# A change to a kernel

A Trainium2 kernel in Tile. Each change is traced through the code before it is run; then its result is given, and at the end why.

## The inputs

From the reference program:

~~~python
D_MODEL = 1024
BATCH = 1
SEQ = 128
DEPTH = 1
DEC_BATCH = 1
DEC_SEQ = 1024
PAST_LEN = 128
GRID_W = 64
MIX_WIDTH = D_MODEL
LRU_WIDTH = MIX_WIDTH // 2
LRU_BLOCKS = 8
LRU_BLOCK_W = LRU_WIDTH // LRU_BLOCKS
LRU_CONV_WIDTH = 4
LRU_CONV_PAD_LEFT = 2
LRU_C = 8.0
RET_WIDTH = MIX_WIDTH - LRU_WIDTH
RET_HEADS = 4
RET_HEAD_DIM = RET_WIDTH // RET_HEADS
RET_CHUNK = 128
IN_WIDTH = 2 * LRU_WIDTH + 4 * RET_WIDTH
FFN_HIDDEN = ((8 * D_MODEL // 3 + 127) // 128) * 128
FFN_CONV_WIDTH = 3
N_MOD = 6
EPS = 1e-6
kernel_name = 'hymba_rglru_retention_convffn_dit_step'
~~~

The reference program's inputs, by name, type and shape:

~~~text
x_prompt: float32 [1, 128, 1024]
x_sample: float32 [1, 1024, 1024]
state_lru_fw: float32 [1, 1, 512]
state_lru_bw: float32 [1, 1, 512]
state_ret_fw: float32 [1, 1, 4, 128, 128]
state_ret_bw: float32 [1, 1, 4, 128, 128]
c: float32 [1, 1024]
c_ctx: float32 [1024]
norm1_w: float32 [1, 1024]
w_mod: float32 [1, 1024, 6144]
b_mod: float32 [1, 6144]
w_in: float32 [1, 1024, 3072]
lru_conv_w: float32 [1, 4, 512]
lru_conv_b: float32 [1, 512]
lru_wa_fw: float32 [1, 8, 64, 64]
lru_ba_fw: float32 [1, 512]
lru_wx_fw: float32 [1, 8, 64, 64]
lru_bx_fw: float32 [1, 512]
lru_lambda_fw: float32 [1, 512]
lru_wa_bw: float32 [1, 8, 64, 64]
lru_ba_bw: float32 [1, 512]
lru_wx_bw: float32 [1, 8, 64, 64]
lru_bx_bw: float32 [1, 512]
lru_lambda_bw: float32 [1, 512]
ret_decay_fw: float32 [1, 4]
ret_decay_bw: float32 [1, 4]
ret_gn_w: float32 [1, 512]
w_out: float32 [1, 1024, 1024]
norm2_w: float32 [1, 1024]
ffn_w_gate: float32 [1, 1024, 2816]
ffn_w_up: float32 [1, 1024, 2816]
ffn_conv_w: float32 [1, 3, 3, 2816]
ffn_conv_b: float32 [1, 2816]
ffn_w_down: float32 [1, 2816, 1024]
final_norm_w: float32 [1024]
~~~

## The kernel

This version passes the check below. Lines that stand in the diff are not repeated here, as marked.

~~~python
import numpy as np
import concourse.bass as bass
import concourse.tile as tile
# ... lines 4 to 9 stand in the diff
D = 1024
T = 1152
NB = 3
BW = 384
NT = 9
KD = 8
LW = 512
FH = 2816
NF = 22
# ... lines 19 to 26 stand in the diff
    def __call__(self):
        self.i += 1
        return self.v[self.i % len(self.v)]
def body(tc, I, O):
    nc = tc.nc
    V, S, G, PE, Q = nc.vector, nc.scalar, nc.gpsimd, nc.tensor, nc.sync
    from contextlib import ExitStack
    ctx = ExitStack()
    with ctx:
        cp_ = ctx.enter_context(tc.tile_pool(name="cst", bufs=1))
        wp = ctx.enter_context(tc.tile_pool(name="wp", bufs=1))
        hp = ctx.enter_context(tc.tile_pool(name="hp", bufs=16))
        pp = ctx.enter_context(tc.tile_pool(name="pp", bufs=1, space=bass.MemoryType.PSUM))
        dp = ctx.enter_context(tc.tile_pool(name="dp", bufs=1, space=bass.MemoryType.DRAM))
        ps = pp.tile([128, 8, 512], F32, name="ps")
        ysc = dp.tile([NT, KD, 128, 128], F32, name="ysc")
        x2sc = dp.tile([NT, 128, D], F32, name="x2sc")
        rvec = dp.tile([2, 4, 128], F32, name="rvec")
        tvec = dp.tile([4, 256], F32, name="tvec")
        mrow = dp.tile([2, 2, D], F32, name="mrow")
        def new(n):
# ... lines 48 to 61 stand in the diff
            return wp.tile([128, 1024], F32R, name="wh", tag="wh", bufs=3)
        def wl():
            return wp.tile([128, 1024], F32R, name="wl", tag="wl", bufs=3)
        def ht_(n=U, dt=F32R, name="h"):
            return hp.tile([128, n], dt, name=name, tag="h")
        pj = tc.tile_pool(name="pj", bufs=1)
        pq = pj.__enter__()
        def u_(name, n=U, dt=F32):
            return pq.tile([128, n], dt, name=name, tag="u", bufs=16)
        def t_(name, n, bufs):
            return pq.tile([128, n], F32, name=name, tag=name, bufs=bufs)
        def pc(o, n=1):
            return par[:, o:o + n]
        hh = [ht_(name="hh") for _ in range(KD)]
        hl = [ht_(name="hl") for _ in range(KD)]
        def b3(v):
            return v.rearrange("p (b n) -> p b n", b=NB)
        def psg(b0):
            return ps[:, b0:b0 + NB, 0:BW]
        gb = Rot([0, 3])
# ... lines 82 to 172 stand in the diff
        na, y, s, s2, p = (sm[:, 16 * i:16 * i + 16] for i in range(1, 6))
        V.tensor_scalar(na, lamdec, -1.0, None, MUL)
        V.tensor_tensor(na, na, lamdec, ALU.min)
        G.tensor_tensor(y, ecol[:, 0:16], na, ALU.pow)
        V.tensor_scalar(s, y, 2.0, None, ADD)
        V.reciprocal(s, s)
        V.tensor_tensor(s, s, y, MUL)
        V.tensor_tensor(s2, s, s, MUL)
        V.tensor_scalar(p, s2, 1.0 / 15.0, None, MUL)
        for n in (13, 11, 9, 7, 5, 3):
            V.scalar_tensor_tensor(p, p, 1.0 / n, s2, ADD, MUL)
        V.scalar_tensor_tensor(p, p, 1.0, s, ADD, MUL)
        V.tensor_scalar(na, lamdec, -1.0, 0.0, MUL, ALU.max)
        V.scalar_tensor_tensor(p, p, 2.0, na, MUL, ADD)
        V.tensor_scalar(negsp, p[:, 0:8], -8.0, None, MUL)
        V.tensor_scalar(halfsp, p[:, 0:8], 4.0, None, MUL)
        ne = pc(P_NE, 28).rearrange("p (i h) -> p i h", h=4)
        rc = rcol.rearrange("p (i h) -> p i h", h=4)
        V.scalar_tensor_tensor(rc[:, 0:3], ne[:, 0:3], -1.0, p[:, None, 8:12].to_broadcast([128, 3, 4]), MUL, MUL)
        V.scalar_tensor_tensor(rc[:, 3:7], ne[:, 3:7], -1.0, p[:, None, 12:16].to_broadcast([128, 4, 4]), MUL, MUL)
        G.tensor_tensor(rcol, ecol, rcol, ALU.pow)
        vec = sm[:, 0:16]
        V.tensor_scalar(vec[:, 0:4], rcol[:, 4:8], pc(P_DL), None, ADD)
        V.tensor_copy(vec[:, 4:8], rcol[:, 12:16])
        V.tensor_copy(vec[:, 8:12], rcol[:, 0:4])
# ... lines 198 to 246 stand in the diff
                    V.scalar_tensor_tensor(xc[:, s:e], lx[:, s + j - 2:e + j - 2], cw[j], xc[:, s:e], MUL, ADD)
            xh, xl = u_("xh", dt=F32R), u_("xl", dt=F32R)
            S.activation(xh, xc, AF.Copy)
            V.tensor_tensor(xl, xc, xh.bitcast(F32), SUB)
            gw = [a.rearrange("p (g m) -> p g m", m=128) for a in wgt]
            def gate(i, dst):
                g = gb()
                gemm_T(g, (gw[0][:, i, :], gw[1][:, i, :]), [xh], [xl])
                S.activation(b3(dst), psg(g), AF.Sigmoid, bias=pc(P_GB + 4 * i + c))
            bufs = []
            for d in range(2):
# ... lines 258 to 267 stand in the diff
                ns, hs = negsp[:, 4 * d + c:4 * d + c + 1], halfsp[:, 4 * d + c:4 * d + c + 1]
                h0 = pc(P_H0 + 4 * d + c)
                S.activation(Tt, P, AF.Tanh, scale=hs)
                S.activation(P, P, AF.Exp, scale=ns)
                V.tensor_tensor(Qq, Qq, xc, MUL)
                V.scalar_tensor_tensor(Tt, P, 1.0, Tt, ADD, MUL)
                V.scalar_tensor_tensor(P, Tt, 2.0, Tt, SUB, MUL)
                S.activation(P, P, AF.Sqrt, scale=-1.0)
                V.tensor_scalar(Tt, Tt, -1.0, 1.0, MUL, ADD)
                V.tensor_tensor(Qq, Qq, P, MUL)
                if d == 0:
                    V.tensor_tensor_scan(P[:, 0:128], Tt[:, 0:128], Qq[:, 0:128], 0.0, MUL, ADD)
                    V.tensor_tensor_scan(P[:, 128:], Tt[:, 128:], Qq[:, 128:], h0, MUL, ADD)
                    V.tensor_copy(nlru[:, c:c + 1], P[:, 0:1])
                else:
                    V.tensor_tensor_scan(P[:, 0:128][:, ::-1], Tt[:, 0:128][:, ::-1], Qq[:, 0:128][:, ::-1],
                                         0.0, MUL, ADD)
                    V.tensor_tensor_scan(P[:, 128:][:, ::-1], Tt[:, 128:][:, ::-1], Qq[:, 128:][:, ::-1],
                                         h0, MUL, ADD)
                    V.tensor_copy(nlru[:, 4 + c:5 + c], P[:, 127:128])
            Pf, Pb = bufs[0][0], bufs[1][0]
            V.tensor_tensor(Pf, Pf, Pb, ADD)
# ... lines 290 to 304 stand in the diff
            for i in range(2):
                Q.dma_start(msk[:, 128 * (i + 1):128 * (i + 2)], rvec[i, h:h + 1].to_broadcast([128, 128]))
            mT, hf, hb = (msk[:, i * 128:(i + 1) * 128] for i in range(3))
            bc = lambda a: a[:, None, :].to_broadcast([128, 3, 128])
            tf, tb = rcol[:, 4 + h:5 + h], rcol[:, 20 + h:21 + h]
            gf, gbk = rcol[:, 8 + h:9 + h], rcol[:, 24 + h:25 + h]
            SB = RSB.rearrange("p (c e) -> p c e", e=128)
            Q.dma_start(SB[:, 7], I["sret"][1, h])
            sf = t_("sf", 128, 2)
            Q.dma_start(sf, I["sret"][0, h])
            tl = lambda v, t: v[:, t * 128:(t + 1) * 128]
            for blk in (2, 1, 0):
                b = sbk()
                for i in range(3):
                    PE.transpose(ps[:, b, i * 128:(i + 1) * 128], tl(RK, 3 * blk + i), ident)
                kb = t_("kb", BW, 2)
                S.activation(kb, ps[:, b, 0:BW], AF.Copy, scale=tb)
                S.activation(RKF[:, blk * BW:(blk + 1) * BW], ps[:, b, 0:BW], AF.Copy, scale=tf)
                b = sbk()
                for i in range(3):
                    PE.transpose(ps[:, b, i * 128:(i + 1) * 128], tl(RV, 3 * blk + i), ident)
                S.activation(RVN[:, blk * BW:(blk + 1) * BW], ps[:, b, 0:BW], AF.Copy)
                for t in (3 * blk + 2, 3 * blk + 1, 3 * blk):
                    c = t - 1
                    if c == 0:
                        continue
                    b = sbk()
                    mm(ps[:, b, 0:128], tl(kb, t % 3), tl(RVN, t), True, True)
                    if c > 0:
                        V.scalar_tensor_tensor(SB[:, c - 1], SB[:, c], gbk, ps[:, b, 0:128], MUL, ADD)
                    else:
                        so = t_("so", 128, 1)
                        V.tensor_copy(so, ps[:, b, 0:128])
                        Q.dma_start(O["nret_bw"][h], so)
            for blk in range(3):
                b = sbk()
                for i in range(3):
                    t = 3 * blk + i
                    mm(ps[:, b, i * 128:(i + 1) * 128], tl(RK, t), tl(RQ, t), True, True)
                am, qf, qb = t_("am", BW, 1), t_("qf", BW, 1), t_("qb", BW, 1)
                r3 = lambda v: v.rearrange("p (c n) -> p c n", n=128)
                V.tensor_tensor(r3(am), r3(ps[:, b, 0:BW]), bc(mT[:, ::-1]), MUL)
                qs = RQ[:, blk * BW:(blk + 1) * BW]
                V.tensor_tensor(r3(qf), r3(qs), bc(hf), MUL)
                V.tensor_tensor(r3(qb), r3(qs), bc(hb), MUL)
                bo = sbk()
                bk = None
                for i in range(3):
                    t = 3 * blk + i
                    c = t - 1
                    o = ps[:, bo, i * 128:(i + 1) * 128]
                    mm(o, tl(am, i), tl(RVN, t), True, c < 0)
                    if c >= 0:
                        mm(o, tl(qb, i), SB[:, c], False, False)
                        mm(o, tl(qf, i), sf, False, True)
                    if c == 7:
                        continue
                    if bk is None:
                        bk = sbk()
                    kv = ps[:, bk, i * 128:(i + 1) * 128]
                    mm(kv, tl(RKF, t), tl(RVN, t), True, True)
                    if c >= 0:
                        s_new = t_("sf", 128, 2)
                        V.scalar_tensor_tensor(s_new, sf, gf, kv, MUL, ADD)
                        sf = s_new
                    else:
# ... lines 371 to 377 stand in the diff
                    st = bnst[:, 6 * i:6 * i + 6]
                    V.bn_stats(st, ps[:, bo, i * 128:(i + 1) * 128])
                    V.bn_aggr(bnag[:, 2 * i:2 * i + 2], st)
                var, rstd = gsc[:, 0:3], gsc[:, 3:6]
                V.tensor_scalar(var, ag[:, :, 1], EPS, None, ADD)
                G.tensor_tensor(rstd, var, mh[:, 0:3], ALU.pow)
                for i in range(3):
                    V.tensor_scalar(tl(on, i), ps[:, bo, i * 128:(i + 1) * 128], bnag[:, 2 * i:2 * i + 1],
                                    rstd[:, i:i + 1], SUB, MUL)
                b = sbk()
# ... lines 388 to 408 stand in the diff
        h2 = [fp.tile([128, KD, U], F32R, name="h2%d" % i) for i in range(2)]
        h2h, h2l = ([v[:, k, :] for k in range(KD)] for v in h2)
        woh = [ht_(D, name="woh") for _ in range(KD)]
        wol = [ht_(D, name="wol") for _ in range(KD)]
        g1 = fp.tile([128, 2048], F32, name="g1", tag="g")
        Y = {}
        def y_load(t, part):
            if part == 0:
                Y[t] = (wr(), wh(), wl())
            y, h, l = Y[t]
            sl = slice(0, 768) if part == 0 else slice(768, 1024)
            ks = slice(0, 6) if part == 0 else slice(6, 8)
            Q.dma_start(y[:, sl].rearrange("p (k i) -> p k i", i=128), ysc[t, ks].rearrange("k p i -> p k i"))
            S.activation(h[:, sl], y[:, sl], AF.Copy)
            V.tensor_tensor(l[:, sl], y[:, sl], h[:, sl].bitcast(F32), SUB)
        def wo_prep(k):
            raw = wr()
            Q.dma_start(raw, I["wout"][k])
            S.activation(woh[k], raw, AF.Copy)
            V.tensor_tensor(wol[k], raw, woh[k].bitcast(F32), SUB)
        def nat(pair, xh, xl, w_h, w_l, first, last):
            for h in range(2):
                for i, (a, w) in enumerate(((xh, w_h), (xh, w_l), (xl, w_h))):
                    mm(ps[:, pair + h, :], a, w[:, h * 512:(h + 1) * 512], first and i == 0, last and i == 2)
        def y_mm(t, k, pair):
            _, h, l = Y[t]
            sl = slice(k * 128, (k + 1) * 128)
            nat(pair, h[:, sl], l[:, sl], woh[k], wol[k], k == 0, k == KD - 1)
        def post(t, pair):
            xv = wr()
            Q.dma_start(xv, I["x"][t * 128:(t + 1) * 128])
            tm = fp.tile([128, D], F32, name="tm", tag="tm", bufs=2)
            c = 0 if t == 0 else 1
            V.tensor_tensor(tm.rearrange("p (h n) -> p h n", h=2), ps[:, pair:pair + 2, :],
                            g1[:, c * D:(c + 1) * D].rearrange("p (h n) -> p h n", h=2), MUL)
            V.tensor_tensor(xv, xv, tm, ADD)
            Q.dma_start(x2sc[t], xv)
            ss, rs = stat[:, t:t + 1], stat[:, 16 + t:17 + t]
            S.activation(tm, xv, AF.Square, accum_out=ss)
            V.tensor_scalar(ss, ss, 1.0 / D, EPS, MUL, ADD)
            G.tensor_tensor(rs, ss, mh[:, 0:1], ALU.pow)
            V.tensor_scalar(tm, xv, rs, None, MUL)
            ht = fp.tile([128, KD, 128], F32, name="ht", tag="ht")
            for q in range(2):
                b = sbk()
                for i in range(4):
                    k = 4 * q + i
                    PE.transpose(ps[:, b, i * 128:(i + 1) * 128], tm[:, k * 128:(k + 1) * 128], ident)
                for i in range(4):
                    k = 4 * q + i
                    S.activation(ht[:, k], ps[:, b, i * 128:(i + 1) * 128], AF.Identity,
                                 bias=Bc2[:, 8 * c + k:8 * c + k + 1], scale=Ac2[:, 8 * c + k:8 * c + k + 1])
            w = [v[:, :, t * 128:(t + 1) * 128] for v in h2]
            V.tensor_copy(w[0], ht)
            V.tensor_tensor(w[1], ht, w[0].bitcast(F32), SUB)
        pr = Rot([0, 2, 4])
        for c in range(2):
            Q.dma_start(g1[:, c * D:(c + 1) * D], mrow[0, c:c + 1].to_broadcast([128, D]))
        pairs = {}
        for t in range(3):
            pairs[t] = pr()
            y_load(t, 0)
        for k in range(6):
            wo_prep(k)
            for t in range(3):
                y_mm(t, k, pairs[t])
        wo_prep(6)
        wo_prep(7)
        for t in range(3):
            y_load(t, 1)
            for k in (6, 7):
                y_mm(t, k, pairs[t])
            post(t, pairs[t])
        for t in range(3, NT):
            p_ = pr()
            y_load(t, 0)
            y_load(t, 1)
            for k in range(KD):
                y_mm(t, k, p_)
            post(t, p_)
        acc = [ht_(D, F32, "acc") for t in range(NT)]
# ... lines 490 to 496 stand in the diff
            g = gb()
            gemm_T(g, w, h2h, h2l)
            S.activation(b3(cva), psg(g), AF.Identity, bias=pc(P_FB + n), scale=pc(P_FW + 9 * n + 4))
            S.activation(b3(gr), psg(g), AF.Copy)
            gs, cs = rs3(gr), rs3(cva)
            for j in range(9):
                dr, dc = j // 3 - 1, j % 3 - 1
                if dr == 0 and dc == 0:
                    continue
                wt = pc(P_FW + 9 * n + j)
                rl, rh, cl, ch = max(0, -dr), 16 - max(0, dr), max(0, -dc), 64 - max(0, dc)
                o = cs[:, rl:rh, cl:ch]
                V.scalar_tensor_tensor(o, gs[:, rl + dr:rh + dr, cl + dc:ch + dc], wt, o, MUL, ADD)
                if dr == 0:
                    o = cva[:, max(0, -dc):128 - max(0, dc)]
                    V.scalar_tensor_tensor(o, gr[:, max(0, dc):128 - max(0, -dc)], wt, o, MUL, ADD)
            S.activation(cva, cva, AF.Gelu_apprx_tanh)
        def ffn_up(n):
            cva = cvs[n % 2]
            w = prep(I["wffn"][n, 1])
            g = gb()
            gemm_T(g, w, h2h, h2l)
            V.tensor_tensor(b3(cva), b3(cva), psg(g), MUL)
            ah, al = A[n % 2]
            S.activation(ah, cva, AF.Copy)
            V.tensor_tensor(al, cva, ah.bitcast(F32), SUB)
            return ah, al
        pf = Rot([6, 0])
        AA = {}
        def down_mm(t, pair, n, w, first, last):
            ah, al = AA[n]
            sl = slice(t * 128, (t + 1) * 128)
            nat(pair, ah[:, sl], al[:, sl], w[0], w[1], first, last)
        def hv(v):
            return v.rearrange("p (h n) -> p h n", h=2)
        def ffn_down(n):
            w = prep(I["wdown"][n])
            for t in range(NT):
                pair = pf()
                down_mm(t, pair, n, w, True, True)
                if n == 0:
                    V.tensor_copy(hv(acc[t]), ps[:, pair:pair + 2, :])
                else:
                    V.tensor_tensor(hv(acc[t]), hv(acc[t]), ps[:, pair:pair + 2, :], ADD)
        ffn_gate(0)
        for n in range(NF):
# ... lines 543 to 553 stand in the diff
            if 0 < n < NF - 1:
                ffn_down(n - 1)
        fnw = fp.tile([128, D], F32, name="fnw", tag="tm", bufs=2)
        Q.dma_start(fnw, I["fnw"].to_broadcast([128, D]))
        for t in range(NT):
            c = 0 if t == 0 else 1
            x2 = wr()
            Q.dma_start(x2, x2sc[t])
            V.tensor_tensor(acc[t], acc[t], g2[:, c * D:(c + 1) * D], MUL)
            V.tensor_tensor(acc[t], acc[t], x2, ADD)
        wa, wb = prep(I["wdown"][NF - 2]), prep(I["wdown"][NF - 1])
        for t in range(NT):
            c = 0 if t == 0 else 1
            pair = pf()
            down_mm(t, pair, NF - 2, wa, True, False)
            down_mm(t, pair, NF - 1, wb, False, True)
            tm = wr()
            V.tensor_tensor(hv(tm), ps[:, pair:pair + 2, :], hv(g2[:, c * D:(c + 1) * D]), MUL)
            V.tensor_tensor(acc[t], acc[t], tm, ADD)
            ss, rs = stat[:, t:t + 1], stat[:, 16 + t:17 + t]
            S.activation(tm, acc[t], AF.Square, accum_out=ss)
            V.tensor_scalar(ss, ss, 1.0 / D, EPS, MUL, ADD)
            G.tensor_tensor(rs, ss, mh[:, 0:1], ALU.pow)
            V.scalar_tensor_tensor(acc[t], acc[t], rs, fnw, MUL, MUL)
            Q.dma_start(O["yp"] if t == 0 else O["ys"][(t - 1) * 128:t * 128], acc[t])
_OUTS = {"yp": (128, D), "ys": (1024, D), "nlru": (128, 8), "nret_fw": (4, 128, 128), "nret_bw": (4, 128, 128)}
def _pack(inputs):
    f = {k: np.asarray(v, dtype=np.asarray(v).dtype) for k, v in inputs.items()}
    col = lambda a, n: np.asarray(a).reshape(n, 128).T
    d = {}
    d["x"] = np.concatenate([f["x_prompt"][0], f["x_sample"][0]], 0)
    par = np.zeros((128, NP), np.float32)
    def put(o, a):
        par[:, o:o + a.shape[1]] = a
    put(P_N1, col(f["norm1_w"][0], 8))
    put(P_N2, col(f["norm2_w"][0], 8))
    put(P_CW, col(f["lru_conv_w"][0], 16))
    put(P_CB, col(f["lru_conv_b"][0], 4))
    for i, n in enumerate(("lru_ba_fw", "lru_bx_fw", "lru_ba_bw", "lru_bx_bw")):
        put(P_GB + 4 * i, col(f[n][0], 4))
    for i, s in enumerate(("fw", "bw")):
        put(P_LAM + 4 * i, col(f["lru_lambda_" + s][0], 4))
        put(P_H0 + 4 * i, col(f["state_lru_" + s][0, 0], 4))
    put(P_GN, col(f["ret_gn_w"][0], 4))
    bm = f["b_mod"][0].reshape(6, D)
    for i, m in enumerate((1, 0, 3, 4)):
        put(P_BM + 8 * i, col(bm[m], 8))
    put(P_FW, f["ffn_conv_w"][0].reshape(9, NF, 128).transpose(2, 1, 0).reshape(128, 9 * NF))
    put(P_FB, col(f["ffn_conv_b"][0], NF))
    p = np.arange(128, dtype=np.float32)
# ... lines 604 to 618 stand in the diff
    for i, n in enumerate(("lru_wa_fw", "lru_wx_fw", "lru_wa_bw", "lru_wx_bw")):
        for b in range(8):
            s = 64 * (b % 2)
            wg[b // 2, s:s + 64, i, s:s + 64] = f[n][0, b]
    d["wgate"] = wg.reshape(4, 128, 512)
    d["sret"] = np.stack([f["state_ret_fw"][0, 0], f["state_ret_bw"][0, 0]])
    d["wout"] = f["w_out"][0].reshape(2, 4, 128, D).transpose(1, 0, 2, 3).reshape(8, 128, D)
    g, u = (f[n][0].reshape(8, 128, NF, 128).transpose(2, 1, 0, 3).reshape(NF, 128, 1024)
            for n in ("ffn_w_gate", "ffn_w_up"))
    d["wffn"] = np.stack([g, u], 1)
    d["wdown"] = f["ffn_w_down"][0].reshape(NF, 128, D)
    d["fnw"] = f["final_norm_w"].reshape(1, D)
    return {k: np.ascontiguousarray(v) for k, v in d.items()}
def kernel(**inputs):
    import concourse.bacc as bacc
    from concourse.bass_utils import run_bass_kernel_spmd
    arrays = _pack(inputs)
    nc = bacc.Bacc("TRN2", target_bir_lowering=False, num_devices=1)
    I = {n: nc.dram_tensor("in_" + n, a.shape, mybir.dt.from_np(a.dtype), kind="ExternalInput").ap()
         for n, a in arrays.items()}
    O = {n: nc.dram_tensor("out_" + n, s, F32, kind="ExternalOutput").ap() for n, s in _OUTS.items()}
    with tile.TileContext(nc) as tc:
        body(tc, I, O)
    r = run_bass_kernel_spmd(nc, [{"in_" + n: a for n, a in arrays.items()}], core_ids=[0]).results[0]
    o = {n: np.asarray(r["out_" + n]) for n in _OUTS}
    nl = o["nlru"].reshape(128, 2, 4).transpose(1, 2, 0).reshape(2, 1, 1, LW)
    return (o["yp"][None], o["ys"][None], np.ascontiguousarray(nl[0]), np.ascontiguousarray(nl[1]),
            o["nret_fw"][None, None], o["nret_bw"][None, None])
~~~

## The check

Each version is built for the chip and then run in the instruction-level simulator with its race detector on. The run must end, and the outputs must be finite and agree with the reference within bounds. A version can fail by a data race, a semaphore race, a deadlock, NaN or inf, wrong values, a read of memory that it has not written, or a refusal by the build. The simulator fills memory that was never written with NaN and refuses most reads of bytes that still belong to an earlier tile. Tile gives a tile its slot at its first write; tiles of one tag take their slots in the order in which the code first writes them, while other ready work may be reordered; a deadlock over slots is found when the kernel is built. The race detector takes semaphore waits and drains, with what follows from them, as order. Queue order serves between TensorE's matmuls and transposes, except in the row-tile case below; on another engine it does not order a compute instruction's write after an earlier compute instruction's read, whatever the distance. It also counts as data races, when nothing orders them, two engines on one PSUM bank and 32-partition quadrant, reads included; two matmuls from different row tiles of one tiling mode into one bank and quadrant; and two Pool instructions in which different Q7 cores both read or both write the same 16 partitions, the cores being counted from each operand's start partition. A wait on an engine's compute instruction covers its earlier compute instructions. Most reads of SBUF or PSUM bytes last written under another tensor's name are refused, padding included.

## Change 1, to the kernel above

~~~diff
--- before.py
+++ after.py
@@ -4,6 +4,7 @@
 from concourse import mybir
 F32 = mybir.dt.float32
 F32R = mybir.dt.float32r
+BF16 = mybir.dt.bfloat16
 AF = mybir.ActivationFunctionType
 ALU = mybir.AluOpType
 MUL, ADD, SUB = ALU.mult, ALU.add, ALU.subtract
@@ -19,8 +20,8 @@
 EPS = 1e-6
 U = T
 P_N1, P_N2, P_CW, P_CB, P_GB, P_LAM, P_H0, P_GN = 0, 8, 16, 32, 36, 52, 60, 68
-P_BM, P_FW, P_FB, P_NE, P_DL, P_C = 72, 104, 302, 324, 352, 353
-NP = 369
+P_BM, P_FW, P_FB, P_NE, P_DL, P_C, P_BG = 72, 104, 302, 324, 352, 353, 369
+NP = 385
 class Rot:
     def __init__(self, views):
         self.v, self.i = views, -1
@@ -48,14 +49,12 @@
             uid[0] += 1
             return cp_.tile([128, n], F32, name="c%d" % uid[0])
         uid = [0]
-        ident, ones, par = new(128), new(128), new(NP)
+        ident, par = new(128), new(NP)
         silu_c, Ac1, Bc1, Ac2, Bc2 = (new(16) for _ in range(5))
-        sm = new(16 * 6)
         rcol, ecol = new(28), new(28)
         negsp, halfsp = new(8), new(8)
         stat, mh = new(32), new(8)
-        nlru, sel = new(8), new(4)
-        selA, selB = sel[:, 0:2], sel[:, 2:4]
+        nlru, b1c, gcol = new(8), new(16), new(16)
         def wr():
             return wp.tile([128, 1024], F32, name="wr", tag="wr", bufs=4)
         def wh():
@@ -82,91 +81,132 @@
         sbk = Rot([6, 7])
         def mm(out, l, r, start, stop):
             PE.matmul(out, l, r, start=start, stop=stop, skip_group_check=True)
-        def prep(src, n=1024):
-            raw, h, l = wr()[:, :n], wh()[:, :n], wl()[:, :n]
-            with tc.high_priority(offset=prep_off[0]):
+        def prep(src, n=1024, hl=None):
+            with tc.high_priority(offset=PREP):
+                raw, h, l = wr()[:, :n], *((wh()[:, :n], wl()[:, :n]) if hl is None else hl)
                 Q.dma_start(raw, src)
                 S.activation(h, raw, AF.Copy)
                 V.tensor_tensor(l, raw, h.bitcast(F32), SUB)
             return h, l
-        prep_off = [0]
-        def gemm_T(b0, w, xh, xl):
+        def gemm_T(b0, w, xh, xl, blks=(0, 1, 2), ks=None):
             h, l = (a.rearrange("p (k m) -> p k m", m=128) for a in w)
             nk = len(xh)
-            for k in range(nk):
+            for k in ks or range(nk):
                 for i, (a, x) in enumerate(((h, xh), (h, xl), (l, xh))):
-                    for b in range(NB):
-                        mm(ps[:, b0 + b, :BW], a[:, k, :], x[k][:, b * BW:(b + 1) * BW],
+                    for j, b in enumerate(blks):
+                        mm(ps[:, b0 + j, :BW], a[:, k, :], x[k][:, b * BW:(b + 1) * BW],
                            k == 0 and i == 0, k == nk - 1 and i == 2)
         Q.dma_start(par, I["par"])
         Q.dma_start(ident, I["ident"])
-        V.memset(ones, 1.0)
         V.memset(ecol, float(np.e))
-        V.memset(selA, 0.0)
-        V.memset(selA[:, 0:1], 1.0)
-        V.memset(selB, 0.0)
-        V.memset(selB[:, 1:2], 1.0)
         V.memset(mh, -0.5)
-        cc = pc(P_C, 16)
-        S.activation(silu_c, cc, AF.Silu)
-        def wm_chunk(j):
-            out = []
-            for q in range(4):
-                raw = wr()
-                Q.dma_start(raw, I["wm"][j, q])
-                out.append(raw.rearrange("p (k f) -> p k f", k=2))
-            return out
-        def cols(rows, n, bank, o):
-            for i in range(n):
-                PE.transpose(ps[:, bank, o + 2 * i:o + 2 * i + 2], rows[0:2, i * 128:(i + 1) * 128],
-                             ident[0:2, 0:2])
-        def colA(dst, src, k0, n, bo, nw):
+        S.activation(silu_c, pc(P_C, 16), AF.Silu)
+        def silu_rows(cb):
+            Q.dma_start(cb, I["crow"].to_broadcast([128, 2 * D]))
+            S.activation(cb, cb, AF.Silu)
+            return cb[:, 0:D], cb[:, D:2 * D]
+        def cond(v, k):
+            return v.rearrange("p (c k) -> p c k", c=2)[:, :, k]
+        def mod_dot(dst, k, raw, rows, junk):
             for c in range(2):
-                V.tensor_tensor(dst[:, 16 // 2 * c + k0:8 * c + k0 + n], src[:, :, c], pc(bo + k0, n), ADD)
-                if nw is not None:
-                    a = dst[:, 8 * c + k0:8 * c + k0 + n]
-                    V.scalar_tensor_tensor(a, a, 1.0, pc(nw + k0, n), ADD, MUL)
-        xt = [u_("xt", D) for t in range(NT)]
-        for t in range(NT):
+                V.scalar_tensor_tensor(junk if c == 0 else raw, raw, 1.0, rows[c], MUL, MUL,
+                                       accum_out=dst[:, 8 * c + k:8 * c + k + 1])
+        crow = silu_rows(pq.tile([128, 2 * D], F32, name="crow"))
+        V.tensor_scalar(b1c[:, 0:8], pc(P_BM, 8), 1.0, None, ADD)
+        V.tensor_scalar(b1c[:, 8:16], pc(P_BM + 24, 8), 1.0, None, ADD)
+        xt = {}
+        def x_load(t):
+            xt[t] = u_("xt", D)
             Q.dma_start(xt[t], I["x"][t * 128:(t + 1) * 128])
-        for t in range(NT):
-            ss = stat[:, t:t + 1]
-            junk = u_("junk", D)
-            S.activation(junk, xt[t], AF.Square, accum_out=ss)
+        def x_norm(t):
+            ss, rs = stat[:, t:t + 1], stat[:, 16 + t:17 + t]
+            S.activation(u_("junk", D), xt[t], AF.Square, accum_out=ss)
             V.tensor_scalar(ss, ss, 1.0 / D, EPS, MUL, ADD)
-            rs = stat[:, 16 + t:17 + t]
             G.tensor_tensor(rs, ss, mh[:, 0:1], ALU.pow)
             V.tensor_scalar(xt[t], xt[t], rs, None, MUL)
-        def mod_first(j):
-            ch = wm_chunk(j)
-            b = sbk()
-            for q in range(4):
-                for kk in range(2):
-                    k = 2 * q + kk
-                    mm(ps[0:2, b, :], silu_c[:, 2 * k:2 * k + 2], ch[q][:, kk, :], k == 0, k == 7)
-            rows = u_("rows", 512)
-            S.activation(rows[0:2, :], ps[0:2, b, :], AF.Copy)
-            b = sbk()
-            cols(rows, 4, b, 0)
-            src = ps[:, b, 0:8].rearrange("p (i c) -> p i c", c=2)
-            colA(Ac1, src[:, 0:2], 2 * j, 2, P_BM, P_N1)
-            colA(Bc1, src[:, 2:4], 2 * j, 2, P_BM + 8, None)
-            for k in (2 * j, 2 * j + 1):
-                g = gb()
-                for t in range(NT):
-                    PE.transpose(ps[:, g + t // 3, (t % 3) * 128:(t % 3 + 1) * 128],
-                                 xt[t][:, k * 128:(k + 1) * 128], ident)
-                th = u_("th")
-                S.activation(th[:, 0:128], ps[:, g, 0:128], AF.Identity,
-                             bias=Bc1[:, k:k + 1], scale=Ac1[:, k:k + 1])
-                S.activation(th[:, 128:BW], ps[:, g, 128:BW], AF.Identity,
-                             bias=Bc1[:, 8 + k:9 + k], scale=Ac1[:, 8 + k:9 + k])
-                S.activation(th[:, BW:].rearrange("p (b n) -> p b n", b=2), ps[:, g + 1:g + 3, 0:BW],
-                             AF.Identity, bias=Bc1[:, 8 + k:9 + k], scale=Ac1[:, 8 + k:9 + k])
-                V.tensor_copy(hh[k], th)
-                V.tensor_tensor(hl[k], th, hh[k].bitcast(F32), SUB)
-        for j in range(4):
-            mod_first(j)
+        tb4 = Rot([4, 5, 6, 7])
+        def mod_first(k):
+            b = tb4()
+            for j in range(KD):
+                mm(ps[0:2, b, 0:128], silu_c[:, 2 * j:2 * j + 2], msh[k][:, j * 128:(j + 1) * 128], j == 0, j == 7)
+            row = t_("sf", 128, 2)
+            S.activation(row[0:2, :], ps[0:2, b, 0:128], AF.Copy)
+            b = tb4()
+            PE.transpose(ps[:, b, 0:2], row[0:2, :], ident[0:2, 0:2])
+            V.tensor_scalar(cond(Bc1, k), ps[:, b, 0:2], pc(P_BM + 8 + k), None, ADD)
+            mod_dot(Ac1, k, msc[k], crow, u_("junk", D))
+            V.tensor_scalar(cond(Ac1, k), cond(Ac1, k), b1c[:, k:k + 1], pc(P_N1 + k), ADD, MUL)
+        def h_block(k, blk):
+            b = tb4()
+            for i in range(3):
+                PE.transpose(ps[:, b, i * 128:(i + 1) * 128], xt[3 * blk + i][:, k * 128:(k + 1) * 128], ident)
+            th = t_("kb", BW, 2)
+            for c, lo, hi in ((0, 0, 128), (1, 128, BW)) if blk == 0 else ((1, 0, BW),):
+                S.activation(th[:, lo:hi], ps[:, b, lo:hi], AF.Identity,
+                             bias=Bc1[:, 8 * c + k:8 * c + k + 1], scale=Ac1[:, 8 * c + k:8 * c + k + 1])
+            sl = slice(blk * BW, (blk + 1) * BW)
+            V.tensor_copy(hh[k][:, sl], th)
+            V.tensor_tensor(hl[k][:, sl], th, hh[k][:, sl].bitcast(F32), SUB)
+        PREP = 0
+        msc, msh = {}, {}
+        def mod_load(k):
+            msc[k], msh[k] = u_("msc", D), u_("msh", D)
+            Q.dma_start(msc[k], I["wm"][0, k])
+            Q.dma_start(msh[k], I["wms"][k])
+        first = [0, 4, 12, 16]
+        wfirst = []
+        mod_load(0)
+        for t in range(3):
+            x_load(t)
+        for k in range(1, KD):
+            if k < 5:
+                j = first[k - 1]
+                wfirst.append(prep(I["win"][j], hl=None if k < 4 else (u_("wh", D, F32R), u_("wl", D, F32R))))
+            mod_load(k)
+        for t in range(3):
+            x_norm(t)
+        for k in range(KD):
+            mod_first(k)
+            h_block(k, 0)
+            for j in range(4):
+                gemm_T(j, wfirst[j], hh, hl, (0,), (k,))
+        for t in range(3, NT):
+            x_load(t)
+            x_norm(t)
+        def m_evac(kind, c, dst):
+            def f(src, lo, hi):
+                d = b3(dst[0])[:, lo:hi]
+                if kind == "x":
+                    S.activation(d, src, AF.Identity, bias=pc(P_CB + c), scale=pc(P_CW + 8 + c))
+                    S.activation(b3(dst[1])[:, lo:hi], src, AF.Copy)
+                elif kind == "k":
+                    S.activation(d, src, AF.Copy, scale=128.0 ** -0.5)
+                else:
+                    S.activation(d, src, {"l": AF.Gelu_apprx_tanh, "g": AF.Silu}.get(kind, AF.Copy))
+            return f
+        early = {}
+        for j, (i, kind) in enumerate(zip(first, "xlkv")):
+            dst = [u_(kind + "0") for _ in range(2 if kind == "x" else 1)]
+            early[i] = dst
+            m_evac(kind, 0, dst)(ps[:, j:j + 1, :BW], 0, 1)
+        for blk in (1, 2):
+            for k in range(KD):
+                h_block(k, blk)
+        for j, (i, kind) in enumerate(zip(first, "xlkv")):
+            g = (0, 2)[j % 2]
+            gemm_T(g, wfirst[j], hh, hl, (1, 2))
+            m_evac(kind, 0, early[i])(ps[:, g:g + 2, :BW], 1, 3)
+        def mtile(i, kind, c):
+            if i in early:
+                return early[i]
+            dst = [u_(kind) for _ in range(2 if kind == "x" else 1)]
+            w = prep(I["win"][i])
+            g = gb()
+            gemm_T(g, w, hh, hl)
+            m_evac(kind, c, dst)(psg(g), 0, 3)
+            mod_step()
+            return dst
+        sm = u_("sm", 96)
         lamdec = sm[:, 0:16]
         V.tensor_copy(lamdec[:, 0:8], pc(P_LAM, 8))
         Q.dma_start(lamdec[:, 8:16], I["decay"].to_broadcast([128, 8]))
@@ -198,49 +238,39 @@
         V.tensor_copy(vec[:, 12:16], rcol[:, 16:20])
         b = sbk()
         PE.transpose(ps[0:16, b, 0:128], vec, ident)
-        vrow = t_("vrow", 128, 1)
+        vrow = t_("so", 128, 1)
         V.tensor_copy(vrow[0:16, :], ps[0:16, b, 0:128])
         for i in range(2):
             Q.dma_start(tvec[:, i * 128:(i + 1) * 128], vrow[4 * i:4 * i + 4, :])
             Q.dma_start(rvec[i], vrow[8 + 4 * i:12 + 4 * i, :])
-        def mod_rows(j, mk):
-            ch = wm_chunk(j)
-            acc2 = [mk() for _ in range(2)]
-            for k in range(KD):
-                for c in range(2):
-                    w = ch[k // 2][:, k % 2, :]
-                    sc = silu_c[:, 2 * k + c:2 * k + c + 1]
-                    if k == 0:
-                        V.tensor_scalar(acc2[c], w, sc, None, MUL)
-                    else:
-                        V.scalar_tensor_tensor(acc2[c], w, sc, acc2[c], MUL, ADD)
+        def mod_bg(m, k, dst, rows, junk):
+            raw = wr()
+            Q.dma_start(raw, I["wm"][m, k])
+            mod_dot(dst, k, raw, rows, junk)
+        def mod_gate(g, grow):
+            for c in range(2):
+                v = gcol[:, 8 * c:8 * c + 8]
+                V.tensor_tensor(v, v, pc(P_BG + 8 * g, 8), ADD)
             b = sbk()
-            mm(ps[0:2, b, :], selA, acc2[0], True, False)
-            mm(ps[0:2, b, :], selB, acc2[1], False, True)
-            rows = acc2[0]
-            S.activation(rows[0:2, :], ps[0:2, b, :], AF.Copy)
-            return rows, acc2[1]
-        mk1 = lambda: t_("macc", 512, 2)
-        def mod_cols(j, dst, k0, bo, nw):
-            rows, _ = mod_rows(j, mk1)
-            b = sbk()
-            cols(rows, 4, b, 0)
-            colA(dst, ps[:, b, 0:8].rearrange("p (i c) -> p i c", c=2), k0, 4, bo, nw)
-        def mod_gate(j, g, half, mk):
-            rows, bt = mod_rows(j, mk)
-            Q.dma_start(bt[0:2, :], I["bgate"][g, half:half + 1].to_broadcast([2, 512]))
-            V.tensor_tensor(rows[0:2, :], rows[0:2, :], bt[0:2, :], ADD)
-            Q.dma_start(mrow[g, :, half * 512:(half + 1) * 512], rows[0:2, :])
+            PE.transpose(ps[0:16, b, 0:128], gcol, ident)
+            S.activation(grow[0:16, :], ps[0:16, b, 0:128], AF.Copy)
+            Q.dma_start(mrow[g].rearrange("c (k n) -> (c k) n", n=128), grow[0:16, :])
+        todo = [(m, k) for m in (1, 2, 3) for k in range(KD)]
+        def mod_step():
+            if not todo:
+                return
+            m, k = todo.pop(0)
+            mod_bg(m, k, (Bc2, Ac2, gcol)[m - 1], crow, pq.tile([128, D], BF16, name="mj"))
+            if m == 1:
+                V.tensor_scalar(cond(Bc2, k), cond(Bc2, k), pc(P_BM + 16 + k), None, ADD)
+            elif m == 2:
+                V.tensor_scalar(cond(Ac2, k), cond(Ac2, k), b1c[:, 8 + k:9 + k], pc(P_N2 + k), ADD, MUL)
+            elif k == 7:
+                mod_gate(0, t_("so", 128, 1))
         def lru(c):
-            wx = prep(I["win"][c])
-            wg = prep(I["win"][4 + c])
             wgt = prep(I["wgate"][c], 512)
-            g = gb()
-            gemm_T(g, wx, hh, hl)
-            lx, xc = u_("lx"), u_("xc")
+            xc, lx = mtile(c, "x", c)
             cw = [pc(P_CW + 4 * j + c) for j in range(4)]
-            S.activation(b3(xc), psg(g), AF.Identity, bias=pc(P_CB + c), scale=cw[2])
-            S.activation(b3(lx), psg(g), AF.Copy)
             for j in (0, 1, 3):
                 for lo, hi in ((0, 128), (128, T)):
                     s, e = (lo + 2 - j, hi) if j < 2 else (lo, hi - 1)
@@ -258,10 +288,7 @@
                 bufs.append((u_("P"), u_("Q")))
                 gate(2 * d, bufs[d][0])
                 gate(2 * d + 1, bufs[d][1])
-            g = gb()
-            gemm_T(g, wg, hh, hl)
-            gl = u_("gl")
-            S.activation(b3(gl), psg(g), AF.Gelu_apprx_tanh)
+            gl, = mtile(4 + c, "l", c)
             for d in range(2):
                 P, Qq = bufs[d]
                 Tt = u_("T")
@@ -290,15 +317,10 @@
             V.tensor_tensor(Pf, Pf, gl, MUL)
             Q.dma_start(ysc[:, 2 * c].rearrange("t p i -> p t i"), Pf.rearrange("p (t i) -> p t i", i=128))
         def ret(h):
-            wv = [prep(I["win"][8 + 4 * j + h]) for j in range(4)]
-            def proj(j, dst, fn, **kw):
-                g = gb()
-                gemm_T(g, wv[j], hh, hl)
-                S.activation(b3(dst), psg(g), fn, **kw)
-            RK, RV, RQ, RKF, RVN, RSB, RG = (u_(n) for n in ("rk", "rv", "rq", "rkf", "rvn", "rsb", "rg"))
-            proj(1, RK, AF.Copy, scale=128.0 ** -0.5)
-            proj(2, RV, AF.Copy)
-            proj(0, RQ, AF.Copy)
+            RK, = mtile(12 + h, "k", h)
+            RV, = mtile(16 + h, "v", h)
+            RQ, = mtile(8 + h, "q", h)
+            RKF, RVN, RSB = (u_(n) for n in ("rkf", "rvn", "rsb"))
             msk = t_("msk", BW, 1)
             tv = tvec[h:h + 1, :]
             Q.dma_start(msk[:, 0:128], bass.AP(tensor=tv.tensor, offset=tv.offset, ap=[[1, 128], [1, 128]]))
@@ -371,7 +393,7 @@
                         so = t_("so", 128, 1)
                         V.tensor_copy(so, kv)
                         Q.dma_start(O["nret_fw"][h], so)
-                on = t_("on", BW, 1)
+                on = t_("kb", BW, 2)
                 bnst, bnag, gsc = t_("bnst", 18, 2), t_("bnag", 6, 2), t_("gsc", 6, 2)
                 ag = bnag.rearrange("p (c n) -> p c n", n=2)
                 for i in range(3):
@@ -388,21 +410,14 @@
                 for i in range(3):
                     PE.transpose(ps[:, b, i * 128:(i + 1) * 128], tl(on, i), ident)
                 V.tensor_scalar(RQ[:, blk * BW:(blk + 1) * BW], ps[:, b, 0:BW], pc(P_GN + h), None, MUL)
-            proj(3, RG, AF.Silu)
+            RG, = mtile(20 + h, "g", h)
             V.tensor_tensor(RG, RG, RQ, MUL)
             Q.dma_start(ysc[:, 2 * h + 1].rearrange("t p i -> p t i"), RG.rearrange("p (t i) -> p t i", i=128))
-        mods = {
-            1: lambda: mod_cols(6, Bc2, 0, P_BM + 16, None),
-            2: lambda: mod_cols(7, Bc2, 4, P_BM + 16, None),
-            3: lambda: mod_cols(8, Ac2, 0, P_BM + 24, P_N2),
-            4: lambda: mod_cols(9, Ac2, 4, P_BM + 24, P_N2),
-            5: lambda: mod_gate(4, 0, 0, mk1),
-            6: lambda: mod_gate(5, 0, 1, mk1),
-        }
+        PREP = 500
         for s in range(8):
             (lru if s % 2 == 0 else ret)(s // 2)
-            if s in mods:
-                mods[s]()
+            mod_step()
+        assert not todo
         Q.dma_start(O["nlru"], nlru)
         pj.__exit__(None, None, None)
         fp = ctx.enter_context(tc.tile_pool(name="fp", bufs=1))
@@ -490,7 +505,14 @@
         A = [(ht_(name="ah"), ht_(name="al")) for _ in range(2)]
         gr, cvs = ht_(dt=F32, name="gr"), [ht_(dt=F32, name="cva") for _ in range(2)]
         rs3 = lambda v: v[:, 128:].rearrange("p (r c) -> p r c", c=64)
-        mk2 = lambda: fp.tile([128, 512], F32, name="macc2", tag="tm", bufs=2)
+        def silu_rows2():
+            out = []
+            for c in range(2):
+                v = fp.tile([128, D], F32, name="cr2", tag="tm", bufs=2)
+                Q.dma_start(v, I["crow"][:, c * D:(c + 1) * D].to_broadcast([128, D]))
+                S.activation(v, v, AF.Silu)
+                out.append(v)
+            return out
         def ffn_gate(n):
             cva = cvs[n % 2]
             w = prep(I["wffn"][n, 0])
@@ -543,11 +565,12 @@
             if n + 1 < NF:
                 ffn_gate(n + 1)
             AA[n] = ffn_up(n)
-            if n == 4:
-                mod_gate(10, 1, 0, mk2)
-            if n == 6:
-                mod_gate(11, 1, 1, mk2)
-            if n == 8:
+            if n == 1:
+                crow2 = silu_rows2()
+            if 2 <= n < 10:
+                mod_bg(4, n - 2, gcol, crow2, fp.tile([128, D], BF16, name="mj2", tag="ht"))
+            if n == 10:
+                mod_gate(1, fp.tile([128, 128], F32, name="grow", tag="tm", bufs=2))
                 g2 = fp.tile([128, 2048], F32, name="g2", tag="g")
                 for c in range(2):
                     Q.dma_start(g2[:, c * D:(c + 1) * D], mrow[1, c:c + 1].to_broadcast([128, D]))
@@ -604,15 +627,15 @@
     ne = np.stack([p + 1, 127 - p, 0 * p + 128, p + 1, 128 - p, p, 0 * p + 128], 1)
     put(P_NE, np.repeat(ne, 4, axis=1))
     par[127, P_DL] = 1.0
+    for i, m in enumerate((2, 5)):
+        put(P_BG + 8 * i, col(bm[m], 8))
     put(P_C, np.stack([col(f["c_ctx"], 8), col(f["c"][0], 8)], 2).reshape(128, 16))
     d["par"] = par
     d["ident"] = np.eye(128, dtype=np.float32)
-    wm = f["w_mod"][0].reshape(4, 2, 128, 6, D).transpose(3, 0, 2, 1, 4)
-    ch = [np.concatenate([wm[1][..., 256 * j:256 * j + 256], wm[0][..., 256 * j:256 * j + 256]], -1) for j in range(4)]
-    for m in (2, 3, 4, 5):
-        ch += [wm[m][..., :512], wm[m][..., 512:]]
-    d["wm"] = np.stack(ch).reshape(12, 4, 128, 1024)
-    d["bgate"] = np.stack([bm[2], bm[5]]).reshape(2, 2, 512)
+    wm = f["w_mod"][0].reshape(D, 6, 8, 128).transpose(1, 2, 3, 0)
+    d["wm"] = wm[[1, 3, 4, 2, 5]]
+    d["wms"] = f["w_mod"][0].reshape(8, 128, 6, 8, 128)[:, :, 0].transpose(2, 1, 0, 3).reshape(8, 128, 1024)
+    d["crow"] = np.concatenate([f["c_ctx"], f["c"][0]]).reshape(1, 2 * D)
     d["decay"] = np.concatenate([f["ret_decay_fw"], f["ret_decay_bw"]], 1)
     d["win"] = f["w_in"][0].reshape(8, 128, 24, 128).transpose(2, 1, 0, 3).reshape(24, 128, 1024)
     wg = np.zeros((4, 128, 4, 128), np.float32)
~~~

### Trace

1. The diff, hunk by hunk.
 - BF16 constant; `P_BG`, with `NP` 369 to 385.
 - Constants: `ones`, `sm`, `sel` dropped; `b1c`, `gcol` added.
 - `prep` gains `hl`; `gemm_T` gains `blks` and `ks`. Modulation is rebuilt: `mod_dot` on VectorE, `mod_first` on PE (banks 4 to 7 through `tb4`), `h_block`, and `mod_load` into tag `u`. `x_load`/`x_norm` also use tag `u`. The first four projections go into banks 0 to 3, then `m_evac`, `early`, `mtile`.
 - `vrow` moves to tag `so`; `mod_rows` becomes `mod_bg`, `mod_gate`, `mod_step`.
 - `lru` and `ret` call `mtile`; `on` moves to tag `kb`; the `mods` table goes.
 - FFN: `crow2` (tag `tm`), `mj2` (tag `ht`), `grow`.
 - `_pack`: `P_BG`, `wm`, `wms`, `crow`.

2. `prep`: `raw, h, l = wr()[:, :n], *(...)` gives three views. With `hl` given, h and l are `u_("wh", D, F32R)` and `u_("wl", D, F32R)`, both [128,1024]. For k = 1, 2, 3 they come from `wh`/`wl`, bufs 3 each, so the fourth pair in tag `u` avoids a shortage there. `raw` cycles over 4 slots and is released after the subtraction. Closed for the `wp` pool.

3. `gemm_T(j, wfirst[j], hh, hl, (0,), (k,))`: `ks or range(nk)` takes (0,) since a one-element tuple is true. At k = 0 start is set on i = 0; at k = 3 neither flag; at k = 7 stop on i = 2. Bank j holds only that group, in columns 0 to 383. Do `mod_first` groups clear its bits? They sit in banks 4 to 7, and the Trainium skill's PSUM page limits the clearing to the output's own bank and quadrants. Closed.

4. `_pack` values: `wm[m,k]` is [p, d] = w_mod[d, m, 128k+p], so `mod_dot` sums over d for each partition's output feature. The order [1,3,4,2,5] gives scale1, shift2, scale2, gate1, gate2, matching `todo` m = 1, 2, 3 and the last m = 4. `wms[k]` is [p, j, n] = w_mod[128j+p, shift1, 128k+n], matching `silu_c[:, 2j:2j+2]` as stationary against `msh[k]` columns. The values agree.

5. Tag `u` at the start. The line `pq.tile([128, n], dt, name=name, tag="u", bufs=16)` is unchanged, so there are 16 slots. First writes in code order:
 - `mod_load(0)`: msc0, msh0 (1, 2).
 - `x_load(0..2)`: xt0 to xt2 (3 to 5).
 - k = 1, 2, 3: a pair each (6 to 11).
 - k = 4: wh, wl, then msc4, msh4 (12 to 15).
 - k = 5: msc5 (16), msh5 (17).
 - k = 6: 18, 19. k = 7: 20, 21.
 - `x_norm(0..2)`: junk (22 to 24).
 - `mod_first(0)`: the junk of `mod_dot` (25).
 So 21 tiles precede the first junk tile against 16 slots. `crow` has its own tag and `hh`/`hl` are in `hp`, so neither counts.

6. Which of the first 16 can be released before the 22nd is written?
 - xt0 to xt2 are read in every `h_block(k, 0)` up to k = 7, so they stay.
 - wh, wl are read by the `gemm_T(3, ...)` calls and again for blocks 1 and 2, so they stay.
 - msc k is read by `mod_dot`, whose first write for c = 0 goes into `u_("junk", D)`, tile 25 or later in the same tag. No msc can be released before tile 25 has a slot.
 - msh k is read only by the eight matmuls of `mod_first(k)`, which need `silu_c` and a bank, and no tag `u` tile. These are the only candidates.

7. How many msh can go? `tb4` starts at bank 4, and each k draws three banks: matmul row, transpose, `h_block`.
 - k = 0: row bank 4, transpose bank 5, `h_block(0,0)` bank 6.
 - k = 1: row bank 7, transpose bank 4, `h_block` bank 5.
 - k = 2: row bank 6.
 The matmuls of k = 0 (bank 4) are ready once msh0 lands, and msh0 is released. The matmuls of k = 1 (bank 7) have no earlier user, so a reordering scheduler may issue them ahead of `h_block(0,0)`, and msh1 is released too. That gives two slots: msh5 and msc6 (tiles 17 and 18).

8. Can k = 2 follow? Its matmuls write `ps[0:2, 6, 0:128]`, which overlaps `ps[:, 6, 0:384]` written by the transposes of `h_block(0,0)` and read by its ACTIVATE. They must come after those. The transposes read `xt[0]` after `V.tensor_scalar(xt[t], xt[t], rs, None, MUL)`, whose `rs` comes from `S.activation(u_("junk", D), xt[t], AF.Square, accum_out=ss)`. That instruction writes tile 22. So msh2 cannot be released before tile 22 has a slot.

9. Could k = 3 or later overtake? Row banks: k = 3 draws 5 (after 6, 7, 4 for k = 2), and bank 5 was used by `h_block(1,0)`, which likewise reads normalised xt. k = 4 draws bank 4, used by `h_block(2,0)`. Each of them waits, through a bank, on an `h_block`, and so on `x_norm`. At most two slots come free.

10. Could a junk tile take one of the two freed slots ahead of msh5? Tiles of one tag are first written in code order, and msh5 to msh7 are written before any junk. The slots therefore go to msh5 and msc6. Tile 19, msh6, then waits for a slot; every remaining holder waits on tile 22 or later; tile 22 stands behind tile 19. The cycle closes: msh6 → msc/msh/xt releases → `h_block(0,0)` or `mod_dot` → junk → msh6. It does not depend on timing, and the high-priority offset `PREP = 0` does not alter tag order.

11. Remaining places. `m_evac` reads banks 0 to 3 before gemms for blocks (1, 2) reuse them; the accesses are on one tracked tile. `mod_step` runs from `mtile`: 24 tiles less 4 early is 20 calls, plus 8 from the final loop, covering 24 items. `gcol` columns 8c+k are all written for k = 0 to 7 before `mod_gate`. `grow` writes mrow as (c k) rows of 128, consistent with 16 transposed rows. `vrow` shares tag `so` with 128 columns, bufs 1; its readers precede the later `so` writes. `on` in `kb` has bufs 2, and the `kb` tiles of the earlier loop are finished. None of these shows a fault.

12. Forecast: the slot cycle over tag `u` in the opening modulation phase is met first, on every schedule, while the kernel is built. It rests on 21 tiles before the first junk tile, 16 slots and at most two early releases. The build should report a deadlock.

Verdict before the run: it deadlocks (chance of passing: 8 in 100).

### Result

The version deadlocked.

~~~text
DeadlockException: Deadlock detected!
Tile wh_883 (needed by I-886, InstActivation from kernel.py::88) is waiting for a slot of tag 'wh' (without tag= or offset=, a tile's tag is its name) of pool 'wp' (bufs=3); all of that tag's slots are held by wh_131, wh_141, wh_151.
Tile msh_175 (needed by I-177, InstDMACopy from kernel.py::155) is waiting for a slot of tag 'u' of pool 'pj' (bufs=16); all of that tag's slots are held by msc_120, msc_136, msc_146, msc_156, msc_166, msc_170, msc_174, msh_147, msh_157, msh_167, msh_171, wh_160, wl_161, xt_124, xt_126, xt_128.
Tile wr_1355 (needed by I-1358, InstDMACopy from kernel.py::87) is waiting for a slot of tag 'wr' (without tag= or offset=, a tile's tag is its name) of pool 'wp' (bufs=4); all of that tag's slots are held by wr_1254, wr_1347, wr_882, wr_976.
If the tiles on a line above must be live at the same time, raise bufs= for their tag or give some of them another tag.
  line 663, in kernel: with tile.TileContext(nc) as tc:
~~~

## Trying a fix

Steps 5 to 10 found this fault. `msh_175` is the msh6 of step 10, waiting for tag `u`. The 16 holders are seven `msc`, four `msh` (k = 2 to 5), `wh_160`, `wl_161` and three `xt`. A repair has to let junk tiles precede the later modulation loads; more slots would cost space.

~~~diff
--- before.py
+++ after.py
@@ -163,9 +163,12 @@
                 j = first[k - 1]
                 wfirst.append(prep(I["win"][j], hl=None if k < 4 else (u_("wh", D, F32R), u_("wl", D, F32R))))
-            mod_load(k)
+            if k < 4:
+                mod_load(k)
         for t in range(3):
             x_norm(t)
         for k in range(KD):
             mod_first(k)
+            if k + 4 < KD:
+                mod_load(k + 4)
             h_block(k, 0)
             for j in range(4):
~~~

Before the first junk tile, tag `u` now holds four modulation pairs, three `xt`, `wh` and `wl`: 13 of 16. Each `mod_first(k)` adds one junk and ends one pair before `mod_load(k + 4)` adds another. The later peak is also 13 before junk: six `xt`, two weights, five early outputs. The waits on `wh` and `wr` should clear with it. No space is added; a value or race fault behind the build error remains the risk. Chance of passing: 77 in 100.

The patched version passed the check.

The pass confirms that junk tiles ahead of the later modulation loads free tag `u`, and that the `wh` and `wr` waits went with it; the patched version was not run on a chip. The patch cures the fault and gives up only early loading: four pairs ahead, not eight. The forecast's later count of 13 stands for the tiles other than junk, but they are not all before it: the last `x_norm` junk precedes the five early outputs. The forecast's "has to" is too strict: junk tiles moved out of tag `u`, as BF16 tiles in the existing tag `mj`, would also break the cycle. The diff is one hunk with two edits, and neither was tested alone.

## Why change 1 failed

The rule that decides the case is stated with the check: tiles of one tag are first written in the order in which the code writes them. A scratch tile therefore cannot pass loads that the code writes before it, even when it is what would release their slots.

Before the change, tag `u` held nine `xt` when the first junk tile was written, and the modulation loads were in tag `wr`.

On a chip. The build stops while the instructions are being ordered, so no program exists and nothing reaches a chip.

The trace in hindsight. Steps 5 to 10 decided it, and they hold: 21 tiles before the first junk, 16 slots and two early releases. The message agrees with their count, and the set of msh tiles still held is what the bank argument of steps 7 to 9 predicts.

Step 2 examined the first weights and did not foresee the `wh` and `wr` waits, which went when only the `mod_load` calls were moved. The places that step 11 closed briefly were not settled by the failed build; the patched version keeps those lines and passed.

To carry over. When a change moves prefetched loads into a shared tag, count in code order the tiles first written ahead of the scratch tile that their consumer writes, and compare with `bufs` plus the releases possible without that scratch. Include releases blocked through a shared PSUM bank.
